# A change to a kernel

A Trainium2 kernel in raw Bass. Each change is traced through the code before it is run; then its result is given, and at the end why.

## The inputs

From the reference program:

~~~python
D_MODEL = 1024
BATCH = 1
SEQ = 1024
DEPTH = 1
A_HEADS = 4
A_HEAD_DIM = 64
A_WIDTH = A_HEADS * A_HEAD_DIM
A_DECAY_LORA = 64
A_ICL_LORA = 64
A_GATE_LORA = 128
A_LN_EPS = 64e-5
B_HEADS = 4
B_HEAD_DIM = 64
B_WIDTH = B_HEADS * B_HEAD_DIM
B_CONV = 4
B_CHUNK = 128
C_Q_HEADS = 8
C_KV_HEADS = 2
C_HEAD_DIM = 64
C_WIDTH = C_Q_HEADS * C_HEAD_DIM
C_KV_WIDTH = C_KV_HEADS * C_HEAD_DIM
WINDOW = 128
C_BLOCK = 128
N_BRANCH = 3
N_GROUPS = 4
EXPERTS_PER_GROUP = 8
N_EXPERTS = N_GROUPS * EXPERTS_PER_GROUP
TOP_K = 2
D_EXPERT = 512
MOE_BLOCK = 128
EPS = 1e-6
ADA_GATE_INIT = 0.5
A_SIZES = (A_WIDTH, A_WIDTH, A_WIDTH, A_DECAY_LORA, A_ICL_LORA, A_GATE_LORA)
A_SHIFT_WIDTH = sum(A_SIZES)
REST_SIZES = (B_WIDTH, B_WIDTH, B_WIDTH, B_WIDTH, B_HEADS, B_HEADS,
              C_WIDTH, C_KV_WIDTH, C_KV_WIDTH, N_BRANCH * D_MODEL)
N_IN = A_SHIFT_WIDTH + sum(REST_SIZES)
kernel_name = 'hybrid_rwkv7_mlstm_swa_hmoe_block'
~~~

The reference program's inputs, by name, type and shape:

~~~text
x: float32 [1, 1024, 1024]
c: float32 [1, 1024]
w_ada: float32 [1, 1024, 6144]
b_ada: float32 [1, 6144]
norm1_g: float32 [1, 1024]
norm2_g: float32 [1, 1024]
w_in: float32 [1, 1024, 5896]
mu_a: float32 [1, 1024]
w0_a: float32 [1, 256]
w2_a: float32 [1, 64, 256]
a0_a: float32 [1, 256]
a2_a: float32 [1, 64, 256]
g2_a: float32 [1, 128, 256]
kk_a: float32 [1, 256]
ka_a: float32 [1, 256]
rk_a: float32 [1, 4, 64]
lnx_g_a: float32 [1, 256]
lnx_b_a: float32 [1, 256]
conv_w_b: float32 [1, 4, 512]
conv_b_b: float32 [1, 512]
bi_b: float32 [1, 4]
bf_b: float32 [1, 4]
hn_g_b: float32 [1, 4, 64]
qn_g_c: float32 [1, 64]
kn_g_c: float32 [1, 64]
sink_c: float32 [1, 8]
w_br_a: float32 [1, 256, 1024]
w_br_b: float32 [1, 256, 1024]
w_br_c: float32 [1, 512, 1024]
w_out: float32 [1, 1024, 1024]
w_rg: float32 [1, 1024, 4]
b_rg: float32 [1, 4]
w_re: float32 [1, 1024, 32]
b_re: float32 [1, 32]
w_e_in: float32 [1, 32, 1024, 1024]
w_e_out: float32 [1, 32, 512, 1024]
~~~

## The kernel

This version passes the check below. Parts that the changes do not touch are left out, as marked.

~~~python
import concourse.bass as bass
from concourse import mybir
from contextlib import ExitStack
T, D = 1024, 1024
P = 128
NT, KT = T // P, D // P
H, N = 4, 64
CH = 8
NG, NE, TOPK, DE = 4, 32, 2, 512
CAP = 96
NX = (T * TOPK - 1) // CAP
NB = NE + NX
NBP = 56
QT = 32
EPS, A_EPS = 1e-6, 64e-5
KAPPA = 0.6065306597126334
BIG = 1e30
def hybrid_block(nc, I, out, dram):
    f32, i32 = mybir.dt.float32, mybir.dt.int32
    ALU, ACT, AX = mybir.AluOpType, mybir.ActivationFunctionType, mybir.AxisListType.X
    ds, ts = bass.ds, bass.ts
    x1_d, xn_d, yslot_d, gates_d, ga_d, mp_d = dram
    ctx = ExitStack()
    with ctx:
        SB = ctx.enter_context(nc.sbuf_tensor("arena", [P, 52992], f32))[:, :]
        PS = [ctx.enter_context(nc.psum_tensor(f"bank{i}", [P, 512], f32))[:, :] for i in range(8)]
        sems = {}
        def sem(name):
            if name not in sems:
                sems[name] = ctx.enter_context(nc.semaphore(name))
            return sems[name]
        def view(off, *dims):
            n = 1
            for d in dims:
                n *= d
            v = SB[:, off:off + n]
            if len(dims) == 2:
                v = v.rearrange("p (a b) -> p a b", a=dims[0])
            if len(dims) == 3:
                v = v.rearrange("p (a b c) -> p a b c", a=dims[0], b=dims[1])
            return v
        G_AX, G_LF, G_Z, G_D, G_MR, G_ARGS, B_CLEARED = range(1, 8)
        G_F, G_ZT, G_ZM, G_MT = range(1, 5)
        F_B, F_A = 2 * NT, 4 * NT
# ... lines 45 to 61 stand in the diff
        TMP0 = 39296
        CS = view(TMP0, 2, 9, 129)
        KK = view(TMP0 + 2322, 2, T)
        BA = view(TMP0 + 4370, 2, T)
        TMP1 = TMP0 + 6418
        RAW = [view(TMP1, 1028), view(TMP1 + 1028, 1028)]
# ... lines 68 to 76 left out
        ident, ones = small(P), small(P)
# ... lines 78 to 82 left out
        id64 = small(N)
# ... lines 84 to 87 left out
        wr = small(KT, 36)
# ... lines 89 to 92 left out
            at_v[0] += n
            return vecs[:, at_v[0] - n:at_v[0]]
        badac, n1g, n2g, mu = vcol(48), vcol(8), vcol(8), vcol(8)
# ... lines 96 to 102 stand in the diff
        sinkr, sinkb = small(8), small(8)
        ss, rstd = small(8), small(8)
        gif = small(NT, 8)
        eps24 = small(1)
# ... lines 107 to 112 stand in the diff
        c_y = view(TMP0 + 4608, 8, N)
        c_mx, c_nm, c_es, c_dn = (view(TMP0 + 5120 + 8 * i, 8) for i in range(4))
        c_k = view(TMP0 + 5160, 2 * P)
        c_sq = view(TMP0, T)
        c_rs = [view(TMP0 + 1024, 512), view(TMP0 + 1536, 512)]
        b0 = [TMP0 + 5416]
# ... lines 119 to 184 left out
        o_x = [view(28672 + 1024 * i, D) for i in range(2)]
        o_n = [view(30720 + 1024 * i, D) for i in range(2)]
# ... lines 187 to 228 left out
        def mm(o, l, r, start=True, stop=True):
            return nc.tensor.matmul(o, l, r, start=start, stop=stop)
        V, A, G, E = nc.vector, nc.scalar, nc.gpsimd, nc.tensor
        TT, TS, STT = V.tensor_tensor, V.tensor_scalar, V.scalar_tensor_tensor
        w_in = I["w_in"][0].rearrange("(k p) n -> p k n", p=P)
# ... lines 234 to 238 left out
        x_t = I["x"][0].rearrange("(t p) n -> t p n", p=P)
# ... lines 240 to 243 left out
        OFF_QK, OFF_VO, OFF_IF, OFF_QC, OFF_KC, OFF_G = 1024, 1536, 2048, 2056, 2568, 2824
# ... lines 245 to 249 left out
        for name in ("b_ada", "norm1_g", "norm2_g", "mu_a", "w0_a", "a0_a", "kk_a", "ka_a", "rk_a", "conv_b_b", "conv_w_b", "c"):
            src = as_rows(I[name])
            vec_rows.append((vrow[n:n + src.shape[0], :], src))
            n += src.shape[0]
        for k, name in enumerate(("qn_g_c", "kn_g_c")):
            for a in range(2):
                vec_rows.append((vrow[n + k:n + k + 1, N * a:N * a + N], I[name]))
        NV = n + 2
# ... lines 258 to 271 stand in the diff
            slot_target.append(slot_count[r % 2])
        s_slot = [sem("weights_slot0"), sem("weights_slot1")]
        fy_in = [(sem("fy_in0"), 0), (sem("fy_in1"), 0), (sem("xs0_in"), 16 * (NE // 2)), (sem("xs1_in"), 16 * (NE // 2))]
        m_in = [(sem("wide_in0"), 80), (sem("wide_in1"), 80), (s_slot[0], slot_target[2]), (s_slot[1], slot_target[3])]
        smalls = [
# ... lines 277 to 283 left out
            (sinkr, I["sink_c"].to_broadcast([P, CH])),
        ]
# ... lines 286 to 304 stand in the diff
                    sp.wait_ge(sem("proj"), (8, 18)[r - 2])
                for dst, src in slot_loads(r):
# ... lines 307 to 316 stand in the diff
            weights(2)
            ada(8)
# ... lines 319 to 322 left out
            def columns(dst, o, c):
                sp.dma_start(dst, w_in[:, :, ds(o + P * c, P)]).then_inc(sem("fill_w"), 16)
            sp.wait_ge(sem("proj"), 26)
            columns(FW, 0, 0)
            sp.wait_ge(sem("proj"), 34)
            sp.dma_start(WA, w_bra).then_inc(sem("merge_w"), 16)
            with sp.Fori(1, NT) as c:
                sp.wait_ge(sem("fill"), 2 * c)
                columns(FW, 0, c)
            sp.wait_ge(sem("fill"), F_B)
# ... lines 333 to 336 left out
            with sp.Fori(1, NT) as c:
                sp.wait_ge(sem("fill"), F_B + 2 * c)
# ... lines 339 to 344 left out
            def weights_b(c):
                sp.dma_start(FWB, w_in[:, :, ds(OFF_G + D + P * c, P)]).then_inc(sem("fill_wb"), 16)
                sp.dma_start(FBB, w_brb[:, :, ds(P * c, P)]).then_inc(sem("fill_wb"), 16)
            sp.wait_ge(sem("fill"), F_A)
# ... lines 349 to 354 left out
            with sp.Fori(1, NT) as c:
                sp.wait_ge(sem("fill"), F_A + 8 * c - 4)
                weights_c(c)
                sp.wait_ge(sem("fill"), F_A + 8 * c)
# ... lines 359 to 362 left out
            sp.wait_ge(sem("fill"), F_A + 8 * NT)
            sp.wait_ge(sem("part_st"), 32 * NT)
            for c in range(KT):
# ... lines 366 to 372 left out
            sp.dma_start(gt1, gates_d[0:1, :].to_broadcast([P, D])).then_inc(sem("gate_in"), 16)
            sp.dma_start(gtb, I["b_ada"][:, 2 * D:3 * D].to_broadcast([P, D])).then_inc(sem("gate_in"), 16)
            sp.wait_ge(sem("m_added"), 2 * NT + 2)
            for dst, src in ((gt2, gates_d[1:2, :]), (gt2b, I["b_ada"][:, 5 * D:6 * D])):
                sp.dma_start(dst[0:CAP, :], src[:, 0:768].to_broadcast([CAP, 768])).then_inc(sem("gt2_in"), 16)
                for t in range(3):
                    sp.dma_start(dst[CAP:P, ts(t, 256)], src[:, 768:D].to_broadcast([QT, 256])).then_inc(sem("gt2_in"), 16)
# ... lines 380 to 386 stand in the diff
                if not first:
                    sp.wait_ge(sem("win_used"), e - 1)
# ... lines 389 to 425 left out
        def _(pool):
            chain = [0]
            def link(ins):
                chain[0] += 1
                ins.then_inc(sem("pool_step"), 1)
# ... lines 431 to 438 stand in the diff
                                pattern=[[1, P]], channel_multiplier=-1))
                link(G.affine_select(out=msk[:, k + 2, :], in_=msk[:, k + 2, :], compare_op=op, fill=0.0, base=0,
                                pattern=[[1, P]], channel_multiplier=-1))
# ... lines 442 to 445 left out
            for a in range(2):
                link(G.memset(blk1[64 * a:64 * a + 64, 64 * a:64 * a + 64], 1.0))
                link(G.memset(hd2[64 * a:64 * a + 64, a:a + 1], 1.0))
                link(G.affine_select(out=id64[64 * a:64 * a + 64, :], in_=id64[64 * a:64 * a + 64, :], compare_op=ALU.not_equal,
                                fill=1.0, base=0, pattern=[[-1, N]], channel_multiplier=1))
            for q in range(7):
# ... lines 452 to 455 left out
                link(G.affine_select(out=v, in_=v, compare_op=ALU.is_ge, fill=0.0, base=0,
                                     pattern=[[-2 * n, m], [0, n]], channel_multiplier=1))
                link(G.affine_select(out=v, in_=v, compare_op=ALU.is_gt, fill=0.0, base=n,
                                     pattern=[[2 * n, m], [0, n]], channel_multiplier=-1))
            link(G.iota(dist, pattern=[[0, 2], [-1, 2 * P]], base=P, channel_multiplier=1,
                        allow_small_or_imprecise_dtypes=True))
            link(G.affine_select(out=dist, in_=dist, compare_op=ALU.is_ge, fill=BIG, base=P,
                                 pattern=[[0, 2], [-1, 2 * P]], channel_multiplier=1))
            link(G.affine_select(out=dist, in_=dist, compare_op=ALU.is_gt, fill=BIG, base=0,
                                 pattern=[[0, 2], [1, 2 * P]], channel_multiplier=-1))
# ... lines 466 to 468 left out
            link(G.memset(VC[:, :, :, 64:65], 1.0))
            link(G.memset(RAW[0][:, 0:3], 0.0))
# ... lines 471 to 477 stand in the diff
            pool.wait_ge(sem("c_normed"), 5)
            def attn(c, first=False):
# ... lines 480 to 503 left out
            def tmix(c, first=False):
# ... lines 505 to 517 left out
                for half in range(2):
                    pool.wait_ge(sem("m_prod"), 4 * c + 3 + half)
                    G.tensor_tensor(mp[:, ts(half, 512)], mp[:, ts(half, 512)], m_t, ALU.add).then_inc(sem("m_added"), 1)
# ... lines 521 to 529 left out
            G.iota(r_io, pattern=[[1, NE]], base=0, channel_multiplier=0, allow_small_or_imprecise_dtypes=True)\
                .then_inc(sem("setup_pool"), 1)
            pool.wait_ge(sem("setup_pool"), R_IOTA)
            G.iota(r_iP, pattern=[[1, P]], base=0, channel_multiplier=0, allow_small_or_imprecise_dtypes=True)\
                .then_inc(sem("setup_pool"), 1)
# ... lines 535 to 570 left out
            for t in range(NT):
                if t >= 4:
                    pool.wait_ge(sem("f_sum"), t - 3)
                for k, ix in enumerate((i_s1, i_s2)):
                    pool.indirect_dma_start(out=f_y[t % 4][k], out_offset=None, in_=yslot_d,
                                            in_offset=bass.IndirectOffsetOnAxis(ap=ix[:, t:t + 1], axis=0))\
# ... lines 577 to 589 stand in the diff
                for q in range(4):
                    mm(PS[6][:, 4 * i + q:4 * i + q + 1], ada_r[i // 2][0:1, ts(q, P)], ones[0:1, 0:1])
            def ada(i):
# ... lines 593 to 599 stand in the diff
                    if i > 4:
# ... lines 601 to 629 stand in the diff
                g[0] += 1
                return ins
            def by_channel(r, n_tiles, after=None):
                pe.wait_ge(s_slot[r % 2], slot_target[r])
# ... lines 634 to 640 stand in the diff
                for half in range(2):
                    pe.wait_ge(sem("c_sq"), 2 * i + half + 1)
                    if i:
                        pe.wait_ge(sem("c_rs"), 2 * i + half - 1)
                    mm(PS[2 + half], blk1, c_sq[:, ts(half, 512)]).then_inc(sem("c_ss"), 1)
# ... lines 646 to 651 left out
            pe.wait_ge(s_slot[1], slot_target[1])
            w1 = RING[1]
            for half in range(2):
                group(512, lambda k: (w1[:, k, 0:P], HT[:, k, ts(half, 512)]))
            c_norm(3)
            ada(6)
            for t in range(NT):
                group(136, lambda k: (HT[:, k, ts(t, P)], w1[:, k, P:264]))
# ... lines 660 to 662 left out
            pe.wait_ge(s_slot[1], slot_target[3])
# ... lines 664 to 684 left out
            def attn_fill(c, first, j0, j1):
                for j in range(j0, j1):
                    half, k = j // 8, j % 8
                    if j == 0:
                        pe.wait_ge(sem("fill_w"), 16 * c + 16)
                    if k == 0 and not (first and half == 0):
                        pe.wait_ge(sem("pa_out"), 2 * c + half)
                    ins = mm(PS[1], FW[:, k, :], HT[:, k, ts(half, 512)], k == 0, k == 7)
                    if k == 7:
                        ins.then_inc(sem("fill"), 1)
# ... lines 695 to 727 left out
            def fill(c, first, j0, j1):
                for j in range(j0, j1):
                    half, k = j // 8, j % 8
# ... lines 731 to 736 left out
                        ins.then_inc(sem("fill"), 1)
# ... lines 738 to 775 left out
            pe.wait_ge(sem("setup_act"), A_TANH)
# ... lines 777 to 809 left out
                        ins.then_inc(sem("fill"), 1)
            def tmix(c, first=False):
# ... lines 812 to 890 left out
                for p in range(2):
                    ins = E.transpose(PS[0][:, ts(p, P)], a_y[:, 2 * p:2 * p + 2, :].rearrange("p a n -> p (a n)"), ident)
# ... lines 893 to 905 left out
                ins.then_inc(sem("m_pair"), 1)
            pe.wait_ge(sem("m_added"), 2 * NT + 16)
# ... lines 908 to 919 stand in the diff
                    ins = mm(PS[6][:, 0:36], o_hT[:, k, :], wr[:, k, :], k == 0, k == KT - 1)
                ins.then_inc(sem("r_mm"), 1)
            for t in range(NT):
                for j in range(2):
                    if t >= 2:
                        pe.wait_ge(sem("o_out"), 2 * (t - 2) + j + 1)
                    for k in range(KT):
                        ins = mm(PS[2 * (t % 2) + j], MT[k][:, ts(t, P)], WO[j][:, k, :], k == 0, k == KT - 1)
# ... lines 928 to 934 left out
            ins = mm(PS[6][:, 64:320], ones, members)
# ... lines 936 to 1040 left out
        def _(act):
            chain = [0]
            def link(ins):
                chain[0] += 1
                ins.then_inc(sem("act_step"), 1)
# ... lines 1046 to 1076 stand in the diff
                b = PS[g[0] % 2]
                g[0] += 1
# ... lines 1079 to 1081 left out
            def c_root(i):
                if i:
                    act.wait_ge(sem("c_normed"), i)
                for half in range(2):
                    act.wait_ge(sem("c_ss"), 2 * i + half + 1)
                    A.activation(c_rs[half], PS[2 + half], ACT.Sqrt, scale=1.0 / N, bias=EPS).then_inc(sem("c_rs"), 1)
            def c_tile(dst, i):
                for half in range(2):
                    b = bank()
                    done(A.activation(dst[:, ts(half, 512)], b, ACT.Copy))
                if i:
                    c_root(i - 1)
                for half in range(2):
                    act.wait_ge(sem("proj_out"), g[0] - 1 + half)
                    A.activation(c_sq[:, ts(half, 512)], dst[:, ts(half, 512)], ACT.Square).then_inc(sem("c_sq"), 1)
            def row(n):
                act.wait_ge(sem("ada_sum"), (5, 6, 11, 12)[n])
                if n:
                    act.wait_ge(sem("row_out"), 16 * n)
                A.activation(rowb[0:1, :], PS[7][0:1, :], ACT.Copy).then_inc(sem("row"), 1)
# ... lines 1102 to 1126 left out
            for t in range(NT):
# ... lines 1128 to 1132 left out
                if t == 3:
# ... lines 1134 to 1137 left out
                    A.activation(g_t, g_t, ACT.Ln, bias=1.0).then_inc(sem("gates_act"), 1)
# ... lines 1139 to 1142 left out
            def attn(c):
# ... lines 1144 to 1149 left out
                A.activation(c_pT[:, 4:8, :], PS[3], ACT.Copy).then_inc(sem("c_pT_out_a"), 1)
                act.wait_ge(sem("mix_yT"), c + 1)
                A.activation(QC[:, :, ts(c, P)], PS[0].rearrange("p (i n) -> p i n", i=4), ACT.Copy).then_inc(sem("mix_done"), 1)
            with act.Fori(0, NT) as c:
                attn(c)
            def root(v, n):
                act.wait_ge(sem("root_asked"), n)
                A.activation(v, v, ACT.Sqrt).then_inc(sem("root_done"), 1)
            def mlstm(c, first=False):
# ... lines 1159 to 1161 left out
                A.activation(b_k, QK[:, 2:4, ts(c, P)], ACT.Copy, scale=N ** -0.5).then_inc(sem("b_k"), 1)
                act.wait_ge(sem("b_scores"), c + 1)
                A.activation(b_kt, PS[3][:, 0:256], ACT.Copy).then_inc(sem("b_kt"), 1)
                act.wait_ge(sem("b_arg"), c + 1)
                A.activation(b_e, b_e, ACT.Exp, scale=-1.0).then_inc(sem("b_exp"), 1)
                if not first:
                    act.wait_ge(sem("part_st"), 16 * c)
                act.wait_ge(sem("fill"), F_B + 2 * c + 1)
                A.activation(ga_o[:, 0:512], PS[5], ACT.Copy).then_inc(sem("ga_out"), 1)
                root(b_ms, c + 1)
                act.wait_ge(sem("fill"), F_B + 2 * c + 2)
                A.activation(ga_o[:, 512:1024], PS[6], ACT.Copy).then_inc(sem("ga_out"), 1)
# ... lines 1174 to 1180 left out
            A.activation(PA[0:64, 6], PA[0:64, 6], ACT.Tanh).then_inc(sem("setup_act"), 1)
            q = 0
            for p in range(2):
                for half in range(2):
                    hs = slice(512 * half, 512 * half + 512)
                    act.wait_ge(sem("a_lora"), q + 1)
                    A.activation(KK[:, p, hs], PS[2 * (q % 2)], ACT.Sigmoid, bias=w0c[:, p:p + 1]).then_inc(sem("a_sig"), 1)
                    A.activation(BA[:, p, hs], PS[2 * (q % 2) + 1], ACT.Sigmoid, bias=a0c[:, p:p + 1]).then_inc(sem("a_sig"), 1)
                    q += 1
            A.activation(PA[:, 7], PA[:, 7], ACT.Sigmoid).then_inc(sem("setup_act"), 1)
            for q in range(4):
                act.wait_ge(sem("a_kk"), q // 2 + 1)
                A.activation(k_sq[q], KK[:, q // 2, ts(q % 2, 512)], ACT.Square).then_inc(sem("a_sq"), 1)
# ... lines 1194 to 1196 left out
            for p in range(2):
                A.activation(k_rn[p], k_rn[p], ACT.Exp, scale=-0.5).then_inc(sem("root_done"), 2)
            act.wait_ge(sem("setup_act"), A_GSIG)
            act.wait_ge(sem("a_prep"), 1)
            def gate(c, n, first=False):
                act.wait_ge(sem("fill"), F_A + 8 * c + 2 * n + 1)
# ... lines 1203 to 1205 left out
            def tmix(c, first=False):
                act.wait_ge(sem("a_nb"), c + 1)
                for p in range(2):
                    A.activation(a_e[:, p, :], CS[:, p, ds(c, 1), :].rearrange("p o n -> p (o n)"), ACT.Exp,
                                 scale=-KAPPA, bias=a_nb[:, p:p + 1])
                    A.activation(a_ei[:, p, :], CS[:, p, ds(c, 1), 1:129].rearrange("p o n -> p (o n)"), ACT.Exp,
                                 scale=KAPPA, bias=a_pb[:, p:p + 1])
                A.activation(a_g, a_sgt, ACT.Exp, scale=-KAPPA).then_inc(sem("a_e"), 1)
                A.activation(a_sg, PA[:, 7, ts(c, P)], ACT.Copy).then_inc(sem("a_sg"), 1)
# ... lines 1215 to 1217 left out
                A.activation(a_tok[:, 1:3, :], PS[1].rearrange("p (a n) -> p a n", a=2), ACT.Copy).then_inc(sem("a_tok"), 1)
                gate(c, 0, first)
                for q in range(1, 7):
                    act.wait_ge(sem("a_A1"), 7 * c + q + 1)
                    A.activation(a_A1, PS[2].rearrange("p (h n) -> p h n", h=H), ACT.Copy).then_inc(sem("a_A1s"), 1)
# ... lines 1223 to 1225 left out
                A.activation(a_AZ[:, :, N:P], PS[5][:, 0:256].rearrange("p (h n) -> p h n", h=H), ACT.Copy).then_inc(sem("a_Zs"), 1)
                gate(c, 2, first)
                act.wait_ge(sem("a_WU"), c + 1)
                A.activation(a_WU, PS[2].rearrange("p (h n) -> p h n", h=H), ACT.Copy).then_inc(sem("a_WUs"), 1)
# ... lines 1230 to 1232 left out
                A.activation(PA[:, 0:2, ts(c, P)], PS[0][:, 0:256].rearrange("p (a n) -> p a n", a=2), ACT.Copy)\
# ... lines 1234 to 1237 left out
            for c in range(KT):
                act.wait_ge(m_in[c % 4][0], m_in[c % 4][1] + 32 * (c // 4) + 32)
                A.activation(GA[c], GA[c], ACT.Sigmoid).then_inc(sem("m_sg"), 1)
            for t in range(NT):
                act.wait_ge(sem("o_x1"), t + 1)
                act.dma_start(x1_t[t], o_x[t % 2]).then_inc(sem(f"rows_st{t % 2}"), 16)
                if t:
# ... lines 1245 to 1256 stand in the diff
            act.wait_ge(sem("router_dve"), SLOTS_KNOWN)
            def xT_out(e, s):
                act.wait_ge(sem("xs_used"), e + 1)
                for k in range(KT):
                    ins = A.activation(e_xT[s][:, k, :], PS[k // 4][:, ts(k % 4, CAP)], ACT.Identity,
                                       scale=sc2[:, k:k + 1], bias=sh2[:, k:k + 1])
                ins.then_inc(sem("e_xT"), 1)
            def hT_out(e):
                act.wait_ge(sem("hT"), e + 1)
                A.activation(e_hT, PS[2][:, 0:4 * CAP].rearrange("p (k n) -> p k n", k=4), ACT.Copy).then_inc(sem("e_hT"), 1)
# ... lines 1267 to 1328 left out
        def _(dve):
            chain = [0]
            dsem = sem("dve_step")
            def link(ins):
                chain[0] += 1
                ins.then_inc(dsem, 1)
                dve.wait_ge(dsem, chain[0])
# ... lines 1336 to 1346 left out
            dve.wait_ge(sem("vecs_T"), 1)
            V.tensor_copy(vecs[:, 0:NV], PS[7][:, 0:NV]).then_inc(sem("setup_dve"), 1)
# ... lines 1349 to 1377 stand in the diff
                link(TT(sc, PS[6][:, 4 * i0 + 8:4 * i0 + 16], badac[:, 4 * i0 + 8:4 * i0 + 16], ALU.add))
                return STT(sc, sc, 1.0, gamma, ALU.add, ALU.mult)
# ... lines 1380 to 1393 stand in the diff
                for half in range(2):
                    dve.wait_ge(sem("c_rs"), 2 * i + half + 1)
                    link(V.reciprocal(c_rs[half], c_rs[half]))
                    ins = STT(dst[:, ts(half, 512)], dst[:, ts(half, 512)], g, c_rs[half], ALU.mult, ALU.mult)
                ins.then_inc(sem("c_normed"), 1)
            dve.wait_ge(sem("small_in"), 16 * len(smalls))
# ... lines 1400 to 1405 left out
            for i in range(4):
                dve.wait_ge(sem("proj_out"), 18 + 2 * i + 2)
                link(TS(QK[:, i], RAW[i % 2][:, 3:3 + T], cw[:, 3, i:i + 1], cb[:, i:i + 1], ALU.mult, ALU.add))
                for j in (2, 1, 0):
                    ins = STT(QK[:, i], RAW[i % 2][:, j:j + T], cw[:, j, i:i + 1], QK[:, i], ALU.mult, ALU.add)
# ... lines 1411 to 1415 left out
            dve.wait_ge(sem("ada_sum"), 12)
# ... lines 1417 to 1421 left out
            STT(g48(g_ax), gif[:, :, 4:8], -1.0, gif[:, :, 4:8], ALU.mult, ALU.max).then_inc(sem("gates_dve"), 1)
            dve.wait_ge(sem("gates_act"), G_LN)
            STT(g48(g_lf), gif[:, :, 4:8], 0.0, g48(g_t), ALU.min, ALU.subtract).then_inc(sem("gates_dve"), 1)
# ... lines 1425 to 1432 left out
            TS(g_D[0:32, :], ident[0:32, 0:32], g_cm[0:32, 127:128], None, ALU.mult).then_inc(sem("gates_dve"), 1)
# ... lines 1434 to 1446 left out
            TS(g_mr[0:32, :], g_cm[0:32, :], g_mc[0:32, 0:1], None, ALU.max).then_inc(sem("gates_dve"), 1)
# ... lines 1448 to 1452 left out
            def attn(c, row):
# ... lines 1454 to 1465 left out
                dve.wait_ge(sem("fill"), 2 * c + 1)
                V.tensor_copy(RAW[0][:, 3:515], PS[1]).then_inc(sem("pa_out"), 1)
# ... lines 1468 to 1479 left out
                dve.wait_ge(sem("fill"), 2 * c + 2)
                V.tensor_copy(RAW[0][:, 515:1027], PS[1]).then_inc(sem("pa_out"), 1)
# ... lines 1482 to 1565 left out
            def gated(c, n, first=False):
                dve.wait_ge(sem("fill"), F_A + 8 * c + 2 * n + 2)
# ... lines 1568 to 1572 left out
                dst = mp[:, ts(n, 512)] if n < 2 else m_t
                TT(dst, m_sg[n % 2], PS[7], ALU.mult).then_inc(sem("m_prod"), 1)
            def tmix(c, first=False):
# ... lines 1576 to 1640 left out
                lk(TT(a_y2, a_tok[:, 2, :].rearrange("p (h n) -> p h n", h=H), bc(a_bon, N), ALU.mult))
# ... lines 1642 to 1654 left out
                TT(ga, ga, PS[n % 4], ALU.mult).then_inc(sem("m_prod"), 1)
            dve.wait_ge(sem("gate_in"), 32)
            link(TT(gt1, gt1, gtb, ALU.add))
# ... lines 1658 to 1667 stand in the diff
                if t >= 2:
                    dve.wait_ge(sem(f"xn_st{t % 2}"), 16 * (t // 2))
                for j in range(2):
# ... lines 1671 to 1682 stand in the diff
                    router(t)
            dve.wait_ge(sem("r_lg"), NT)
            V.memset(r_pre[:, 0], 0.0)
            dve.wait_ge(sem("setup_pool"), R_IOTA)
# ... lines 1687 to 1693 left out
            link(STT(r_g4[0], r_g4[0], 99.0, i4, ALU.mult, ALU.add))
            link(V.tensor_reduce(out=gi, in_=r_g4[0], axis=AX, op=ALU.min))
            link(TT(r_g4[2], i4, bc(gi, 4), ALU.not_equal))
            em4 = r_em.rearrange("p t (g e) -> p t g e", g=NG)
            for g in range(NG):
                ins = STT(em4[:, :, g, :], bc(r_g4[2][:, :, g], 8), -BIG, r_lg[:, :, 4 + 8 * g:12 + 8 * g], ALU.mult, ALU.add)
# ... lines 1700 to 1730 left out
            dve.wait_ge(sem("setup_pool"), R_IOTAP)
# ... lines 1732 to 1765 left out
            def y_out(e, s, wait):
                for u in range(2):
                    dve.wait_ge(sem("y"), 2 * e + u + 1)
                    if u == 0 and wait is not None:
# ... lines 1770 to 1802 left out
def kernel(**inputs):
# ... lines 1804 to 1808 left out
    for name, a in inputs.items():
        a = np.ascontiguousarray(a)
        arrays[f"in_{name}"] = a
        I[name] = nc.dram_tensor(f"in_{name}", a.shape, mybir.dt.from_np(a.dtype), kind="ExternalInput").ap()
# ... lines 1813 to 1821 left out
~~~

## The check

Each version is built for the chip and then run in the instruction-level simulator with its race detector on. The run must end, and the outputs must be finite and agree with the reference within bounds. A version can fail by a data race, a semaphore race, a deadlock, NaN or inf, wrong values, a read of memory that it has not written, or a refusal by the build. The simulator fills memory that was never written with NaN and refuses most reads of bytes that still belong to an earlier tile.

## Change 1, to the kernel above

~~~diff
--- before.py
+++ after.py
@@ -45,17 +45,21 @@
         G_LN, G_DONE = range(1, 3)
         VECS, MOD1 = range(1, 3)
         R_MS, R_PLACES, SLOTS_KNOWN = range(1, 4)
-        CONSTS, R_IOTA, R_IOTAP = range(1, 4)
+        IDENT, CONSTS, R_IOTA, R_IOTAP = range(1, 5)
         COND, ADA_ROW0, ADA_ROW2, A_TANH, A_GSIG = range(1, 6)
         ROOT_KK = NT
+        K_ACT, K_DVE = (1, 4, 7), (0, 2, 3, 5, 6)
+        HT_A, HT_V = NT + 2 * len(K_ACT), NT + 2 * len(K_DVE)
         ROOT_A = ROOT_KK + 4
         RING = [view(0, 8, 512), view(4096, 8, 512)]
         HT = view(8192, KT, T)
         PA = view(16384, 8, T)
         ADA = [view(16384, 8, 512), view(20480, 8, 512)]
+        ADA_W = [ADA[0], ADA[1], view(24576, 8, 512), RING[1]]
         QK = view(24576, 4, T)
         VO = view(28672, NT, 512)
-        XB = [view(28672 + 1024 * i, D) for i in range(4)]
+        XP = [view(28672 + 2048 * i, 2, D) for i in range(4)]
+        XB = [XP[t // 2][:, t % 2] for t in range(NT)]
         QC = view(32768, 4, T)
         KC = view(36864, 9 * P)
         VC = view(38016, 9, 2, 65)
@@ -96,7 +100,7 @@
         w0c, a0c, kkc, kac, rkc = (vcol(2) for _ in range(5))
         cb, cw, cond, qkg = vcol(4), vcol(16), vcol(8), vcol(2)
         cw = cw.rearrange("p (j i) -> p j i", j=4)
-        vrow = view(24576, P)
+        vrow = view(TMP0 + 1024, P)
         sh1, sc1, sh2, sc2 = small(8), small(8), small(8), small(8)
         kac1 = small(2)
         bif = small(8)
@@ -107,6 +111,7 @@
         rowb = VO[:, 6]
         ada_r = [view(TMP0 + 5416, 512), view(TMP0 + 4096, 512)]
         acc = small(512)
+        acc3 = RAW[1][:, 512:1024]
         c_sc = view(TMP0, 8, 2 * P)
         c_pT = view(TMP0 + 2048, 16, P)
         c_q = view(TMP0 + 4096, 4, P)
@@ -258,14 +263,12 @@
         def slot_loads(r):
             w = RING[r % 2]
             if r == 0:
-                return [(w[:, :, P * i + N * a:P * i + N * a + N],
-                         w_in[:, :, OFF_QC + 256 * a + N * i:OFF_QC + 256 * a + N * i + N])
-                        for i in range(4) for a in range(2)]
+                return [(w[:, :, :], w_in[:, :, OFF_QC:OFF_QC + 512])]
             if r == 1:
                 return [(w[:, :, 0:256], w_in[:, :, OFF_KC:OFF_KC + 256]),
                         (w[:, :, 256:264], w_in[:, :, OFF_IF:OFF_IF + 8])]
             return [(w[:, :, :], w_in[:, :, (OFF_QK, OFF_VO)[r - 2]:(OFF_QK, OFF_VO)[r - 2] + 512])]
-        slot_count = [16, 16]
+        slot_count = [0, 16]
         slot_target = []
         for r in range(4):
             slot_count[r % 2] += 16 * len(slot_loads(r))
@@ -286,19 +289,18 @@
         block = ctx.enter_context(nc.Block())
         @block.sync
         def _(sp):
-            for t in range(4):
-                sp.dma_start(XB[t], x_t[t]).then_inc(sem(f"rows_in{t % 4}"), 16)
+            for i in range(4):
+                sp.dma_start(XP[i], x_t[2 * i:2 * i + 2].rearrange("t p n -> p t n")).then_inc(sem(f"rows_in{i}"), 16)
             sp.wait_ge(sem("vecs_in"), 16 * len(vec_rows))
             def ada(i):
                 if i == 4:
                     sp.wait_ge(sem("ada_sum"), 1)
                 if i >= 5:
                     sp.wait_ge(sem("ada_acc"), 1 if i == 5 else i - 3)
-                dst, loaded = (RING[i - 2], s_slot[i - 2]) if i in (2, 3) else (ADA[i % 2], sem(f"wide_in{i % 2}"))
+                dst = ADA_W[i] if i < 4 else ADA[i % 2]
+                loaded = s_slot[1] if i == 3 else sem("wide_in2") if i == 2 else sem(f"wide_in{i % 2}")
                 sp.dma_start(dst, w_ada[:, :, 512 * i:512 * i + 512]).then_inc(loaded, 16)
             def weights(r):
-                if r == 0:
-                    sp.wait_ge(sem("ada_sum"), 2)
                 if r == 1:
                     sp.wait_ge(sem("ada_acc"), 2)
                 if r >= 2:
@@ -307,10 +309,9 @@
                     sp.dma_start(dst, src).then_inc(s_slot[r % 2], 16)
             for i in range(4):
                 ada(i)
-            for t in range(4, NT):
-                sp.wait_ge(sem("x_used"), t - 3)
-                sp.dma_start(XB[t % 4], x_t[t]).then_inc(sem(f"rows_in{t % 4}"), 16)
             weights(0)
+            for dst, src in smalls:
+                sp.dma_start(dst, src).then_inc(sem("small_in"), 16)
             weights(1)
             for i in range(4, 8):
                 ada(i)
@@ -380,7 +381,7 @@
             for t in range(NT):
                 if t >= 2:
                     sp.wait_ge(sem(f"rows_st{t % 2}"), 16 * (t // 2))
-                    sp.wait_ge(sem("o_norm"), t - 1)
+                    sp.wait_ge(sem("x_norm"), NT + t - 1)
                     sp.wait_ge(sem("o_ss"), t - 1)
                 sp.dma_start(o_x[t % 2], x_t[t]).then_inc(sem(f"rows_in{t % 2}"), 16)
             def expert_weights(e, s, first):
@@ -431,8 +432,8 @@
                 pool.wait_ge(sem("pool_step"), chain[0])
             link(G.memset(ones, 1.0))
             link(G.memset(ident, 0.0))
-            link(G.affine_select(out=ident, in_=ident, compare_op=ALU.not_equal, fill=1.0, base=0,
-                                 pattern=[[-1, P]], channel_multiplier=1))
+            G.affine_select(out=ident, in_=ident, compare_op=ALU.not_equal, fill=1.0, base=0,
+                            pattern=[[-1, P]], channel_multiplier=1).then_inc(sem("setup_pool"), 1)
             link(G.memset(msk, 1.0))
             for k, op in ((0, ALU.is_gt), (1, ALU.is_ge)):
                 link(G.affine_select(out=msk[:, k, :], in_=msk[:, k, :], compare_op=op, fill=0.0, base=0,
@@ -471,7 +472,7 @@
             link(G.memset(RAW[1][:, 0:3], 0.0))
             link(G.iota(i_tok, pattern=[[P, NT]], base=0, channel_multiplier=1))
             G.memset(eps24, 1e-24).then_inc(sem("setup_pool"), 1)
-            pool.wait_ge(sem("x_used"), NT)
+            pool.wait_ge(sem("proj"), 8)
             for b in range(NE, NB):
                 pool.dma_start(ys_b[b].rearrange("p (a n) -> p a n", a=8), KC[0:CAP, 0:P].unsqueeze(1).to_broadcast([CAP, 8, P]))\
                     .then_inc(sem("slots_zero"), 16)
@@ -577,13 +578,13 @@
                         .then_inc(fy_in[t % 4][0], 16)
         @block.tensor
         def _(pe):
-            pe.wait_ge(sem("setup_pool"), CONSTS)
+            pe.wait_ge(sem("setup_pool"), IDENT)
             pe.wait_ge(sem("vecs_in"), 16 * len(vec_rows))
             E.transpose(PS[7][:, 0:NV], vrow[0:NV, :], ident[0:NV, 0:NV]).then_inc(sem("vecs_T"), 1)
             def ada_row(i):
-                pe.wait_ge(s_slot[0] if i else sem("wide_in0"), 16)
+                pe.wait_ge(sem(f"wide_in{i}"), 16)
                 for k in range(KT):
-                    ins = mm(PS[7 - i][0:1, :], cond[:, k:k + 1], (RING[0] if i else ADA[0])[:, k, :], k == 0, k == KT - 1)
+                    ins = mm(PS[7 - i][0:1, :], cond[:, k:k + 1], ADA_W[i][:, k, :], k == 0, k == KT - 1)
                 ins.then_inc(sem("ada_sum"), 1)
             def ada_columns(i):
                 pe.wait_ge(sem("setup_act"), ADA_ROW2 if i else ADA_ROW0)
@@ -593,7 +594,7 @@
                 pe.wait_ge(sem("ada_acc"), i // 2 + 1 if i < 4 else i - 1)
                 if i % 6 < 4:
                     for q in range(4):
-                        ins = mm(PS[6][:, 4 * i + q:4 * i + q + 1], acc[:, ts(q, P)], ones[:, 0:1])
+                        ins = mm(PS[6][:, 4 * i + q:4 * i + q + 1], (acc3 if i == 3 else acc)[:, ts(q, P)], ones[:, 0:1])
                 else:
                     if i == 4:
                         pe.wait_ge(sem("setup_dve"), VECS)
@@ -601,29 +602,41 @@
                         pe.wait_ge(sem("row"), (5, 10, 11).index(i) + 1)
                     ins = mm(PS[7][:, :], ones, acc)
                 ins.then_inc(sem("ada_sum"), 1)
+            def x_transposes(t):
+                pe.wait_ge(sem("x_norm"), t + 1)
+                if t >= 2:
+                    pe.wait_ge(sem("xT_a"), t - 1)
+                    pe.wait_ge(sem("xT_v"), t - 1)
+                for k in range(KT):
+                    ins = E.transpose(PS[2 * (t % 2) + k // 4][:, ts(k % 4, P)], XB[t][:, ts(k, P)], ident)
+                ins.then_inc(sem("x_used"), 1)
+            for t in range(4):
+                x_transposes(t)
             pe.wait_ge(sem("setup_act"), COND)
             ada_row(0)
+            for t in range(4, NT):
+                x_transposes(t)
             ada_row(2)
             ada_columns(0)
             ada_columns(2)
             ada(1)
             ada(3)
-            for t in range(NT):
-                pe.wait_ge(sem("x_norm"), t + 1)
-                if t >= 2:
-                    pe.wait_ge(sem("xT_a"), t - 1)
-                    pe.wait_ge(sem("xT_v"), t - 1)
-                for k in range(KT):
-                    ins = E.transpose(PS[2 * (t % 2) + k // 4][:, ts(k % 4, P)], XB[t % 4][:, ts(k, P)], ident)
-                ins.then_inc(sem("x_used"), 1)
+            pe.wait_ge(sem("setup_pool"), CONSTS)
             pe.wait_ge(sem("xT_a"), NT)
             pe.wait_ge(sem("xT_v"), NT)
+            def modulated(half, k):
+                if k in K_ACT:
+                    pe.wait_ge(sem("xT_a"), NT + len(K_ACT) * half + K_ACT.index(k) + 1)
+                else:
+                    pe.wait_ge(sem("xT_v"), NT + len(K_DVE) * half + K_DVE.index(k) + 1)
             g = [0]
-            def group(width, operands, lastslot=None):
+            def group(width, operands, ready=None):
                 b = PS[g[0] % 2]
                 if g[0] >= 2:
                     pe.wait_ge(sem("proj_out"), g[0] - 1)
                 for k in range(KT):
+                    if ready is not None:
+                        modulated(ready, k)
                     l, r = operands(k)
                     ins = mm(b[:, 0:width], l, r, k == 0, k == KT - 1)
                 ins.then_inc(sem("proj"), 1)
@@ -634,7 +647,11 @@
                 w = RING[r % 2]
                 for i in range(n_tiles):
                     for half in range(2):
-                        group(512, lambda k: (w[:, k, ts(i, P)], HT[:, k, ts(half, 512)]))
+                        if r == 0:
+                            group(512, lambda k: (w[:, k, :].rearrange("p (a i n) -> p i a n", a=2, i=4)[:, i],
+                                                  HT[:, k, ts(half, 512)]), half if i == 0 else None)
+                        else:
+                            group(512, lambda k: (w[:, k, ts(i, P)], HT[:, k, ts(half, 512)]))
                     if after:
                         after(i)
             def c_norm(i):
@@ -908,12 +925,12 @@
             pe.wait_ge(sem("m_prod"), 4 * NT + 16)
             pe.wait_ge(sem("merge_w"), 48)
             def router(t):
-                pe.wait_ge(sem("o_norm"), t + 1)
+                pe.wait_ge(sem("x_norm"), NT + t + 1)
                 for k in range(KT):
                     ins = E.transpose(PS[4 + k // 4][:, ts(k % 4, P)], o_n[t % 2][:, ts(k, P)], ident)
-                ins.then_inc(sem("o_T"), 1)
-                pe.wait_ge(sem("o_hT_a"), t + 1)
-                pe.wait_ge(sem("o_hT_v"), t + 1)
+                ins.then_inc(sem("x_used"), 1)
+                pe.wait_ge(sem("xT_a"), HT_A + t + 1)
+                pe.wait_ge(sem("xT_v"), HT_V + t + 1)
                 if t:
                     pe.wait_ge(sem("r_lg"), t)
                 for k in range(KT):
@@ -1046,31 +1063,38 @@
                 act.wait_ge(sem("act_step"), chain[0])
             for dst, src in vec_rows:
                 act.dma_start(dst, src).then_inc(sem("vecs_in"), 16)
-            for dst, src in smalls:
-                act.dma_start(dst, src).then_inc(sem("small_in"), 16)
+            def squares(t):
+                act.wait_ge(sem(f"rows_in{t // 2}"), 16)
+                return A.activation(c_sq, XB[t], ACT.Square, accum_out=ss[:, t:t + 1])
+            def x_out(t):
+                act.wait_ge(sem("x_used"), t + 1)
+                A.activation(HT[:, 0:4, ts(t, P)], PS[2 * (t % 2)].rearrange("p (k n) -> p k n", k=4), ACT.Copy)\
+                    .then_inc(sem("xT_a"), 1)
+            for t in range(4):
+                ins = squares(t)
+            link(ins)
+            A.activation(ss[:, 0:4], ss[:, 0:4], ACT.Sqrt, scale=1.0 / D, bias=EPS).then_inc(sem("x_ss"), 1)
             act.wait_ge(sem("setup_dve"), VECS)
             A.activation(cond, cond, ACT.Silu).then_inc(sem("setup_act"), 1)
+            for t in range(4):
+                ins = squares(t + 4)
+            link(ins)
+            A.activation(ss[:, 4:8], ss[:, 4:8], ACT.Sqrt, scale=1.0 / D, bias=EPS).then_inc(sem("x_ss"), 1)
+            for t in range(4):
+                x_out(t)
+            act.wait_ge(sem("ada_sum"), 1)
+            A.activation(ada_r[0][0:1, :], PS[7][0:1, :], ACT.Copy).then_inc(sem("setup_act"), 1)
+            for t in range(4, NT):
+                x_out(t)
+            act.wait_ge(sem("ada_sum"), 2)
+            A.activation(ada_r[1][0:1, :], PS[5][0:1, :], ACT.Copy).then_inc(sem("setup_act"), 1)
+            act.wait_ge(sem("xT_a"), NT)
+            act.wait_ge(sem("setup_dve"), MOD1)
+            for half in range(2):
+                for k in K_ACT:
+                    h = HT[:, k, ts(half, 512)]
+                    A.activation(h, h, ACT.Identity, scale=sc1[:, k:k + 1], bias=sh1[:, k:k + 1]).then_inc(sem("xT_a"), 1)
             act.wait_ge(sem("setup_pool"), CONSTS)
-            def squares(t):
-                act.wait_ge(sem(f"rows_in{t % 4}"), 16 * (t // 4) + 16)
-                if t:
-                    act.wait_ge(sem("x_ss"), t)
-                link(A.activation(c_sq, XB[t % 4], ACT.Square, accum_out=ss[:, t:t + 1]))
-                A.activation(ss[:, t:t + 1], ss[:, t:t + 1], ACT.Sqrt, scale=1.0 / D, bias=EPS).then_inc(sem("x_ss"), 1)
-            for t in range(4):
-                squares(t)
-            for n in range(2):
-                act.wait_ge(sem("ada_sum"), n + 1)
-                A.activation(ada_r[n][0:1, :], PS[7 - 2 * n][0:1, :], ACT.Copy).then_inc(sem("setup_act"), 1)
-            act.wait_ge(sem("setup_dve"), MOD1)
-            for t in range(NT):
-                act.wait_ge(sem("x_used"), t + 1)
-                for k in range(4):
-                    ins = A.activation(HT[:, k, ts(t, P)], PS[2 * (t % 2)][:, ts(k, P)], ACT.Identity,
-                                       scale=sc1[:, k:k + 1], bias=sh1[:, k:k + 1])
-                ins.then_inc(sem("xT_a"), 1)
-                if t + 4 < NT:
-                    squares(t + 4)
             g = [0]
             def bank():
                 act.wait_ge(sem("proj"), g[0] + 1)
@@ -1245,12 +1269,12 @@
                     act.wait_ge(sem("o_ss"), t)
                 link(A.activation(o_sq, o_x[t % 2], ACT.Square, accum_out=ss[:, t:t + 1]))
                 A.activation(ss[:, t:t + 1], ss[:, t:t + 1], ACT.Sqrt, scale=1.0 / D, bias=EPS).then_inc(sem("o_ss"), 1)
-                act.wait_ge(sem("o_norm"), t + 1)
+                act.wait_ge(sem("x_norm"), NT + t + 1)
                 act.dma_start(xn_t[t], o_n[t % 2]).then_inc(sem(f"xn_st{t % 2}"), 16)
-                act.wait_ge(sem("o_T"), t + 1)
+                act.wait_ge(sem("x_used"), NT + t + 1)
                 for k in range(4):
                     ins = A.activation(o_hT[:, k, :], PS[4][:, ts(k, P)], ACT.Identity, scale=sc2[:, k:k + 1], bias=sh2[:, k:k + 1])
-                ins.then_inc(sem("o_hT_a"), 1)
+                ins.then_inc(sem("xT_a"), 1)
             for n, v in enumerate((r_g4[1].rearrange("p a b -> p (a b)"), r_8[5])):
                 act.wait_ge(sem("r_arg"), n + 1)
                 A.activation(v, v, ACT.Exp).then_inc(sem("r_exp"), 1)
@@ -1349,29 +1373,38 @@
             dve.wait_ge(sem("setup_dve"), VECS)
             link(TS(qkg[:, 0:1], qkg[:, 0:1], N ** -0.5, None, ALU.mult))
             link(TS(kac1, kac, -1.0, 1.0, ALU.mult, ALU.add))
-            def norm(t):
-                dve.wait_ge(sem("x_ss"), t + 1)
-                r = rstd[:, t:t + 1]
-                link(V.reciprocal(r, ss[:, t:t + 1]))
-                TS(XB[t % 4], XB[t % 4], r, None, ALU.mult).then_inc(sem("x_norm"), 1)
+            def norms(n):
+                dve.wait_ge(sem("x_ss"), n + 1)
+                link(V.reciprocal(rstd[:, 4 * n:4 * n + 4], ss[:, 4 * n:4 * n + 4]))
+                for t in range(4 * n, 4 * n + 4):
+                    TS(XB[t], XB[t], rstd[:, t:t + 1], None, ALU.mult).then_inc(sem("x_norm"), 1)
+            def x_out(t):
+                dve.wait_ge(sem("x_used"), t + 1)
+                V.tensor_copy(HT[:, 4:8, ts(t, P)], PS[2 * (t % 2) + 1].rearrange("p (k n) -> p k n", k=4))\
+                    .then_inc(sem("xT_v"), 1)
             def ada(i):
                 if i == 3:
                     dve.wait_ge(s_slot[1], 16)
                 else:
                     dve.wait_ge(sem(f"wide_in{i % 2}"), 16 * (i // 2 if i > 3 else 1))
-                if i > 1:
-                    dve.wait_ge(sem("ada_sum"), max(i, 3))
+                if i > 3:
+                    dve.wait_ge(sem("ada_sum"), i)
                 w = RING[1] if i == 3 else ADA[i % 2]
-                link(TS(acc, w[:, 0, :], cond[:, 0:1], None, ALU.mult))
+                to = acc3 if i == 3 else acc
+                link(TS(to, w[:, 0, :], cond[:, 0:1], None, ALU.mult))
                 for k in range(1, KT):
-                    ins = STT(acc, w[:, k, :], cond[:, k:k + 1], acc, ALU.mult, ALU.add)
+                    ins = STT(to, w[:, k, :], cond[:, k:k + 1], to, ALU.mult, ALU.add)
                     if k < KT - 1:
                         link(ins)
                 ins.then_inc(sem("ada_acc"), 1)
+            norms(0)
+            for t in range(4):
+                x_out(t)
+            norms(1)
             dve.wait_ge(sem("setup_act"), COND)
             ada(1)
-            for t in range(4):
-                norm(t)
+            for t in range(4, NT):
+                x_out(t)
             ada(3)
             def modulation(i0, sh, sc, gamma):
                 link(TT(sh, PS[6][:, 4 * i0:4 * i0 + 8], badac[:, 4 * i0:4 * i0 + 8], ALU.add))
@@ -1380,14 +1413,12 @@
             dve.wait_ge(sem("ada_sum"), 4)
             modulation(0, sh1, sc1, n1g).then_inc(sem("setup_dve"), 1)
             dve.wait_ge(sem("setup_dve"), MOD1)
-            for t in range(NT):
-                dve.wait_ge(sem("x_used"), t + 1)
-                for k in range(4, 8):
-                    ins = TS(HT[:, k, ts(t, P)], PS[2 * (t % 2) + 1][:, ts(k - 4, P)], sc1[:, k:k + 1], sh1[:, k:k + 1],
-                             ALU.mult, ALU.add)
-                ins.then_inc(sem("xT_v"), 1)
-                if t + 4 < NT:
-                    norm(t + 4)
+            dve.wait_ge(sem("xT_a"), NT)
+            dve.wait_ge(sem("xT_v"), NT)
+            for half in range(2):
+                for k in K_DVE:
+                    h = HT[:, k, ts(half, 512)]
+                    TS(h, h, sc1[:, k:k + 1], sh1[:, k:k + 1], ALU.mult, ALU.add).then_inc(sem("xT_v"), 1)
             def c_norm(i):
                 dst = QC[:, i] if i < 4 else KC[:, P:]
                 g = qkg[:, 0:1] if i < 4 else qkg[:, 1:2]
@@ -1658,10 +1689,10 @@
             dve.wait_ge(sem("gt2_in"), 128)
             TT(gt2, gt2, gt2b, ALU.add)
             def router(t):
-                dve.wait_ge(sem("o_T"), t + 1)
+                dve.wait_ge(sem("x_used"), NT + t + 1)
                 for k in range(4, 8):
                     ins = TS(o_hT[:, k, :], PS[5][:, ts(k - 4, P)], sc2[:, k:k + 1], sh2[:, k:k + 1], ALU.mult, ALU.add)
-                ins.then_inc(sem("o_hT_v"), 1)
+                ins.then_inc(sem("xT_v"), 1)
                 dve.wait_ge(sem("r_mm"), t + 1)
                 TT(r_lg[:, t, :], PS[6][:, 0:36], br, ALU.add).then_inc(sem("r_lg"), 1)
             for t in range(NT):
@@ -1671,12 +1702,12 @@
                     dve.wait_ge(sem("o_mm"), 2 * t + j + 1)
                     TT(o_n[t % 2][:, ts(j, 512)], PS[2 * (t % 2) + j], gt1[:, ts(j, 512)], ALU.mult).then_inc(sem("o_out"), 1)
                 dve.wait_ge(sem("o_out"), 2 * t + 2)
-                dve.wait_ge(sem(f"rows_in{t % 2}"), 32 + 16 * (t // 2) + 16)
+                dve.wait_ge(sem(f"rows_in{t % 2}"), 16 + 16 * (t // 2) + 16)
                 TT(o_x[t % 2], o_x[t % 2], o_n[t % 2], ALU.add).then_inc(sem("o_x1"), 1)
                 dve.wait_ge(sem("o_ss"), t + 1)
                 r = rstd[:, t:t + 1]
                 link(V.reciprocal(r, ss[:, t:t + 1]))
-                TS(o_n[t % 2], o_x[t % 2], r, None, ALU.mult).then_inc(sem("o_norm"), 1)
+                TS(o_n[t % 2], o_x[t % 2], r, None, ALU.mult).then_inc(sem("x_norm"), 1)
                 if t == NT - 1:
                     router(t)
                 if t < NT - 1:
~~~

### Trace

1. Hunks in order.
- Constants: `IDENT` shifts `CONSTS, R_IOTA, R_IOTAP` to 2, 3, 4. `K_ACT`, `K_DVE`, `HT_A` = 8+6 = 14 and `HT_V` = 8+10 = 18 are new. `ADA_W[2]` sits at 24576. `XP`/`XB` hold eight row tiles, 28672 to 36864.
- `vrow` moves to TMP0+1024, and `acc3` is in RAW[1].
- Slot 0 becomes one load, and `slot_count` starts at [0, 16].
- SP: four paired row loads, a new `wide_in2`, no wait in `weights(0)`, and `smalls` issued here. The `o_norm` wait becomes `x_norm`.
- Pool: the ident select increments `setup_pool`; the zeroing DMAs wait for `proj` 8.
- **PE**: transposes move ahead, tiles 0 to 3 before the ada work and tiles 4 to 7 behind `ada_row(0)`, with waits per k and a strided stationary operand. The router's semaphores are renamed.
- ACT: batched squares, raw copies into HT, in-place modulation, router renames.
- DVE: batched norms, raw copies, in-place modulation, `acc3`, and the `rows_in` base falls from 32 to 16.

2. Space: do the moved buffers collide? `c_sq` is TMP0..+1024 and `vrow` is +1024..+1152, so they only touch. `c_rs[0]` shares vrow's bytes but is written after `c_ss`, which PE issues long after the vrow transpose. `acc3` is TMP0+7446+512 = +7958..+8470. Pool's memset covers RAW[1] columns 0:3 only. `ada_r` is +5416..+5928 and +4096..+4608, both clear. `ADA_W[2]` covers 24576..28672, which is QK. DVE first writes QK after `proj_out` 20, and PE issued `ada_row(2)` before those groups.

3. XB spans VO and QC. ACT writes QC[0] after `proj` 1, and PE transposed all eight tiles before that group. `rowb` = VO[:,6] lies at 31744, inside XB[3]; `row(0)` waits for `ada_sum` 5, after the transposes. KC starts at 36864, exactly where XB ends. Pool's zeroing DMA reads KC[:, 0:P], while c_norm writes `KC[:, P:]`.

4. Row loads: pair i gives `rows_in{i}` one 16. `squares(0)` and `squares(1)` wait for `rows_in0`, and `squares(7)` for `rows_in3`. Later o_x loads take `rows_in0` to 32 at t=0 and to 80 at t=6. DVE waits 16+16*(t//2)+16 = 32 and 80, which matches.

5. ACT squares: four activations write `c_sq` with no wait between them. Is that a hazard? Nobody reads c_sq here, and the ScalarE queue is strict FIFO. `link(ins)` waits for the fourth before Sqrt reads ss[:,0:4]. Batch two writes ss[:,4:8] while DVE reads ss[:,0:4], so the bytes are disjoint. DVE rewrites XB[0..3] only after `x_ss` 1, and XB[4..7] after `x_ss` 2.

6. Does the new order cycle?
- PE transposes 0 and 1 freely, then t=2 waits for `xT_a` 1 and `xT_v` 1.
- ACT reaches x_out(0) after VECS, Silu and squares 4 to 7. None of these needs PE beyond `vecs_T`, which is earlier.
- DVE does norms(0), then x_out(0..3). PE reaches x_used 4, and DVE goes on to norms(1), whose `x_ss` 2 is already posted.
- PE runs `ada_row(0)` after COND, and ACT copies PS[7] at `ada_sum` 1.
- Transpose 4 needs `x_norm` 5 and xT 3. Transpose 7 needs xT 6, which DVE gives after ada(1). ada(1) needs only COND and `wide_in1`.
- ACT finishes x_out(7) and waits for `ada_sum` 2. PE posts it once `wide_in2` is 16, a load SP issues with no wait but that for `vecs_in`.
- DVE ada(3) posts `ada_acc` 2, PE ada(3) makes `ada_sum` 4, and modulation gives MOD1.
The chain closes with no loop.

7. Banks: transposes use PS[2*(t%2)] and the bank after it. ACT reads the even one, DVE the odd one. The wait `t - 1` on both semaphores means tile t-2 has left. PS[7] is rewritten by `ada_row(0)` after COND, which follows VECS, the copy out. Projection groups reuse PS[0] and PS[1] after both counts reach NT.

8. Ada buffers: DVE ada(3) now skips its `ada_sum` wait, but writes `acc3` while PE may read `acc`. ada(4) rewrites `acc` after `ada_sum` 4, beyond PE's read for ada(1). RAW[1] is next filled far after PE ada(3). SP ada(4) overwrites ADA[0] after `ada_sum` 1, ada(5) overwrites ADA[1] after `ada_acc` 1, and weights(1) overwrites RING[1] after `ada_acc` 2. `wide_in0` is 32 for ada(4), the value DVE awaits.

9. Slots: targets are 16 for r=0, 16+32 = 48 for r=1, 32 for r=2 and 64 for r=3. weights(2) waits for `proj` 8, when all four tiles by two halves have read RING[0]. `m_in` takes its two slot bases from the same list.

10. Modulation: ACT rewrites HT k=4 and k=7, which DVE filled. ACT waits for `xT_a` NT and MOD1 but not `xT_v`. Is DVE's fill ordered? MOD1's increment is on a DVE instruction issued after x_out(7). VectorE is strict FIFO, and linked operations with completion waits stand between them. DVE itself waits for `xT_a` NT before k=0, 2, 3. The two k sets are disjoint and cover 0..7.

11. PE waits: half 0, k=0 wants `xT_v` 9; half 0, k=7 wants `xT_a` 11. Half 1 wants `xT_v` 14 at k=0, `xT_v` 18 at k=6 and `xT_a` 14 at k=7. Tile i=1 starts after those last values, so its unguarded reads are covered. `ready=0` passes because the test is `is not None`.

12. Stationary operand: column (a,i,n) = 256a+64i+n, and the picked view is [P,2,64] with steps 256 and 1. Output row 64a+n equals the old P*i+N*a+n packing. Is it legal? Partitions come from dim 0, and the ISA's tensor layout has room for later dims. The operand is fp32, so fast weight load is off. Whether the builder accepts two free dims there is not printed, which leaves some doubt.

13. Pool: PE's first wait needs ident and `ones`; `ones` was linked before ident. The unlinked ident select precedes linked Pool work, and the second increment is on the eps24 memset much later, so value 1 comes from ident. ACT dropped CONSTS before its squares, which read nothing Pool makes there. Left-out Pool lines might write TMP0; that is not visible.

14. Router: `x_norm` is 8 after phase one, then NT+t+1 gives 9 to 16. `x_used` behaves the same way. `xT_a` starts at 14 and `xT_v` at 18, and the waits add t+1. Each semaphore keeps one incrementing engine, so no foreign increment meets a wait. `smalls` still counts into `small_in`, and SP issues them before any blocking ada wait.

15. No fault was found. The riskiest new access is ACT's in-place scale of HT k=4 and 7, closed by `act.wait_ge(sem("setup_dve"), MOD1)` behind DVE's x_out. What remains is the two-dim stationary view and the unseen lines. The forecast is a pass.

Verdict before the run: it passes the check (chance of passing: 79 in 100).

### Result

The version was refused by the build.

~~~text
AssertionError: matmul: the stationary operand (lhsT) lowers to [[52992, 128], [256, 2], [1, 64]], which must be a [K, M] pattern with exactly one free dimension (got 3 dims including the partition dim); slice or rearrange lhsT so its free dims merge (the compiler back end: "RHS AP can only have one free dimension")
  line 668, in _: by_channel(0, 4, after_q)
  line 651, in by_channel: group(512, lambda k: (w[:, k, :].rearrange("p (a i n) -> p i a n", a=2, i=4)[:, i],
  line 641, in group: ins = mm(b[:, 0:width], l, r, k == 0, k == KT - 1)
  line 235, in mm: return nc.tensor.matmul(o, l, r, start=start, stop=stop)
~~~

## Trying a fix

The message prints the stationary operand as 128 partitions in steps of 52992, the arena's row, then `[256, 2]` and `[1, 64]`: two free dims where the builder takes one. Step 12 derived this view and only doubted it. Change 1 loads slot 0 in the input's column order, 256a+64i+n, so the `r == 0` branch of `by_channel` picks tile i as two runs of 64, 256 columns apart, which cannot merge. A repair must place both runs next to each other in `RING[0]`. The eight loads do that at 128i+64a and are known to build; reordering in one DMA would need partition, k, a, i and n apart. The early, unblocked issue and the `ready` waits stay. No other printed stationary operand has this shape.

~~~diff
--- before.py
+++ after.py
@@ -264,5 +264,7 @@
             w = RING[r % 2]
             if r == 0:
-                return [(w[:, :, :], w_in[:, :, OFF_QC:OFF_QC + 512])]
+                return [(w[:, :, P * i + N * a:P * i + N * a + N],
+                         w_in[:, :, OFF_QC + 256 * a + N * i:OFF_QC + 256 * a + N * i + N])
+                        for i in range(4) for a in range(2)]
             if r == 1:
                 return [(w[:, :, 0:256], w_in[:, :, OFF_KC:OFF_KC + 256]),
@@ -648,9 +650,6 @@
                 for i in range(n_tiles):
                     for half in range(2):
-                        if r == 0:
-                            group(512, lambda k: (w[:, k, :].rearrange("p (a i n) -> p i a n", a=2, i=4)[:, i],
-                                                  HT[:, k, ts(half, 512)]), half if i == 0 else None)
-                        else:
-                            group(512, lambda k: (w[:, k, ts(i, P)], HT[:, k, ts(half, 512)]))
+                        group(512, lambda k: (w[:, k, ts(i, P)], HT[:, k, ts(half, 512)]),
+                              half if r == 0 and i == 0 else None)
                     if after:
                         after(i)
~~~

`w[:, k, ts(i, P)]` has one free dim of 128, and the packing restores output row 64a+n. The list gives `slot_target` 128 for r=0 and 144 for r=2, from a start of 0, and `m_in` follows it. Groups with i=0 keep their waits for each k. The risk lies in what the build had not reached: the ACT and DVE streams, the unlinked squares into `c_sq`, and left-out uses of `TMP0`. These keep the forecast short of certain. Chance of passing: 77 in 100.

The patched version failed with a data race.

~~~text
RaceCondition: Single-core race (core 0)
WRITE(arena) without proper synchronization with prior op WRITE(arena) which is Activation instruction #17, but this WRITE is only synchronized with Activation instructions through #0.
Prior Instruction I-3531 : ACT Activation wait:S[rows_in0]>=16 out=[dt.float32@arena_set+39296:[[52992, 128], [1, 1024]], dt.float32@arena_set+51914:[[52992, 128], [1, 1]]] in=[dt.float32@arena_set+28672:[[52992, 128], [1, 1024]], 0, 1, 0] func=ActivationFunctionType.Square 
Current Instruction I-3533 : ACT Activation wait:S[rows_in0]>=16 out=[dt.float32@arena_set+39296:[[52992, 128], [1, 1024]], dt.float32@arena_set+51915:[[52992, 128], [1, 1]]] in=[dt.float32@arena_set+29696:[[52992, 128], [1, 1024]], 0, 1, 0] func=ActivationFunctionType.Square 
Prior Instruction Traceback:
  File 
~~~

### A second try, on top of the first

The first fault is gone; the build now completes and a race that it hid shows. In the message, 39296 is `TMP0`, so both instructions write all 1024 columns of `c_sq`. The prior one, #17, reads 28672, `XB[0]`, and writes 51914; the current one reads 29696, `XB[1]`, and writes 51915: `squares(0)` and `squares(1)`. The traceback is cut at `File`. Change 1 took `link` out of `squares` and links only the fourth, so successive writes of `c_sq` have only queue order, which step 5 took to suffice. Both batches do this. Each square must complete before the next overwrites `c_sq`; linking each call does so without space for more scratch buffers, and each `Sqrt` stays batched. The other new ACT and DVE loops write distinct columns.

~~~diff
--- before.py
+++ after.py
@@ -1071,12 +1071,10 @@
                     .then_inc(sem("xT_a"), 1)
             for t in range(4):
-                ins = squares(t)
-            link(ins)
+                link(squares(t))
             A.activation(ss[:, 0:4], ss[:, 0:4], ACT.Sqrt, scale=1.0 / D, bias=EPS).then_inc(sem("x_ss"), 1)
             act.wait_ge(sem("setup_dve"), VECS)
             A.activation(cond, cond, ACT.Silu).then_inc(sem("setup_act"), 1)
             for t in range(4):
-                ins = squares(t + 4)
-            link(ins)
+                link(squares(t + 4))
             A.activation(ss[:, 4:8], ss[:, 4:8], ACT.Sqrt, scale=1.0 / D, bias=EPS).then_inc(sem("x_ss"), 1)
             for t in range(4):
~~~

Each square now increments `act_step` and ACT waits for it, so no two writes of `c_sq` are open, across the batches too. The fourth link still stands before each `Sqrt`. No wait on another engine is added, so no cycle arises. What was not yet run may still hide a race: ACT's scaling of k=4 and k=7, which relies on `MOD1` covering DVE's earlier copies, and the moved `vrow` and `acc3`. Chance of passing: 77 in 100.

The patched version passed the check.

The run confirms both patches together, in the simulator and not on a chip; neither was passed alone. They cure both faults for the check. Given up are the single 512-column load and the overlap of successive squares; the front's new order stays. "Each square must complete before the next overwrites `c_sq`" holds for the check: no printed line reads these squares, only `ss`, so the printed code shows no wrong value without the second patch. Alternating scratch buffers with waits on reuse would be another repair. The first try's "A repair must place both runs next to each other in `RING[0]`" is too strong: the message also offers slicing, and two stationary operands of 64 columns each, written to partitions 0:64 and 64:128 of the bank, would each have one free dim; that was not run.

## Why change 1 failed

The deciding rule comes from the build: a matmul's stationary operand has exactly one free dimension, so its free dims have to merge. Before the change the eight loads did the permutation, and `ts(i, P)` read adjacent columns.

The second rule comes from the race detector: two writes of the same bytes on an engine such as ScalarE need a completion wait or an explicit drain between them. `link` inside `squares` supplied it before. TensorE's accumulating matmuls are not held to this: the eight of `group` write one bank with no wait for one another's completion, in versions that passed.

On a chip. The build refuses this version, so no program exists and nothing reaches a chip.

The trace in hindsight. Step 12 reached the right line and computed the right view. It then leaned on "the ISA's tensor layout has room for later dims", a statement about operands in general, and left the matmul's own limit as "some doubt". Step 15 carried that doubt into a pass. The arithmetic was within reach: 64 × 1 is not 256, so the dims cannot merge. Knowing the matmul's rule on its stationary operand, that gives the refusal. The remark about fast weight load has no bearing on legality.

Step 5 closed too easily. It saw four activations write `c_sq` with no wait between them, and took "strict FIFO" and the absence of a reader to settle it. The check asks for completion between two such ScalarE writes of the same bytes, read or not, and the first try's run showed that race once the build went through. The other reuse that the trace argued for, such as the scaling of k=4 and k=7 behind `MOD1`, stands unaltered in the patched version, which passed.

To carry over. When a layout permutation moves from a DMA into a matmul's `lhsT`, write out the lowered steps and counts and check that the free dims merge into one; the allowance of several dims for engine operands in general does not carry over to it. When a `link` is taken out of a loop, look also for scratch that each pass overwrites: for the check, queue order on an engine such as ScalarE does not order two writes of the same bytes, even if nobody reads them; TensorE's matmuls that accumulate in one bank are the exception seen here.
